# A change to a kernel

A Trainium2 kernel in Tile. Each change is traced through the code before it is run; then its result is given, and at the end why.

## The inputs

From the reference program:

~~~python
D_MODEL = 1024
BATCH = 1
SEQ = 512
DEPTH = 2
GRID_W = 64
CTX_LEN = 256
MLA_HEADS = 4
MLA_Q_RANK = 256
MLA_KV_RANK = 128
MLA_NOPE = 128
MLA_ROPE = 64
MLA_V = 128
MLA_SCALE = (MLA_NOPE + MLA_ROPE) ** -0.5
Q_BLOCK = 128
ROPE_BASE = 10000.0
ML_HEADS = 4
ML_DH = 64
ML_W = ML_HEADS * ML_DH
ML_CHUNK = 128
LRU_W = 256
LRU_BLOCKS = 4
LRU_BD = LRU_W // LRU_BLOCKS
CONV_W = 4
CONV_LEFT = 2
LRU_C = 8.0
D_FF = 4 * D_MODEL
EPS = 1e-6
MLA_IN = MLA_Q_RANK + MLA_KV_RANK + MLA_ROPE
ML_IN = 4 * ML_W + 4 * ML_HEADS
LRU_IN = 2 * LRU_W
D_IN = MLA_IN + ML_IN + LRU_IN
MIX_W = MLA_HEADS * MLA_V + ML_W + LRU_W
kernel_name = "hymba_style_mla_mlstm_rglru_diffusion_trunk"
_drawn_inputs = setup_inputs
def setup_inputs(seed: int = 0) -> dict:
    key = jax.random.key(seed)
    ks = jax.random.split(key, 24)
    L = DEPTH
    nrm = lambda k, shape, s: jax.random.normal(k, shape, jnp.float32) * s
    gk = jax.random.split(ks[11], 4)
    f_bias = jnp.linspace(3.0, 6.0, ML_HEADS, dtype=jnp.float32)
    ml_gate_bias = jnp.concatenate([
        nrm(gk[0], (L, ML_HEADS), 0.1),
        f_bias + nrm(gk[1], (L, ML_HEADS), 0.1),
        nrm(gk[2], (L, ML_HEADS), 0.1),
        f_bias + nrm(gk[3], (L, ML_HEADS), 0.1)], axis=-1)
    a0 = jax.random.uniform(ks[18], (L, 2, LRU_W), jnp.float32, minval=0.9, maxval=0.999)
    return {
        "x": nrm(ks[0], (BATCH, SEQ, D_MODEL), 1.0),
        "c": nrm(ks[1], (BATCH, D_MODEL), 1.0),
        "ctx": nrm(ks[2], (BATCH, CTX_LEN, D_MODEL), 1.0),
        "c_ctx": nrm(ks[3], (D_MODEL,), 1.0),
        "w_mod": nrm(ks[4], (L, D_MODEL, 6 * D_MODEL), 0.5 * D_MODEL ** -0.5),
        "b_mod": nrm(ks[5], (L, 6 * D_MODEL), 0.02),
        "w_in": nrm(ks[6], (L, D_MODEL, D_IN), D_MODEL ** -0.5),
        "mla_g_q": 1.0 + nrm(ks[7], (L, MLA_Q_RANK), 0.1),
        "mla_w_uq": nrm(ks[8], (L, MLA_Q_RANK, MLA_HEADS * (MLA_NOPE + MLA_ROPE)), MLA_Q_RANK ** -0.5),
        "mla_g_kv": 1.0 + nrm(ks[9], (L, MLA_KV_RANK), 0.1),
        "mla_w_ukv": nrm(ks[10], (L, MLA_KV_RANK, MLA_HEADS * (MLA_NOPE + MLA_V)), MLA_KV_RANK ** -0.5),
        "ml_gate_bias": ml_gate_bias,
        "lru_conv_w": nrm(ks[12], (L, CONV_W, LRU_W), CONV_W ** -0.5),
        "lru_conv_b": nrm(ks[13], (L, LRU_W), 0.02),
        "lru_w_a": nrm(ks[14], (L, 2, LRU_BLOCKS, LRU_BD, LRU_BD), LRU_BD ** -0.5),
        "lru_b_a": nrm(ks[15], (L, 2, LRU_W), 0.02),
        "lru_w_x": nrm(ks[16], (L, 2, LRU_BLOCKS, LRU_BD, LRU_BD), LRU_BD ** -0.5),
        "lru_b_x": nrm(ks[17], (L, 2, LRU_W), 0.02),
        "lru_lam": jnp.log(a0) - jnp.log1p(-a0),
        "w_out": nrm(ks[19], (L, MIX_W, D_MODEL), MIX_W ** -0.5),
        "w_ff1": nrm(ks[20], (L, D_MODEL, D_FF), D_MODEL ** -0.5),
        "w_ff2": nrm(ks[21], (L, D_FF, D_MODEL), D_FF ** -0.5),
        "final_g": 1.0 + nrm(ks[22], (D_MODEL,), 0.1),
    }
def setup_inputs(seed=0):
    import zlib
    import numpy as np
    out = dict(_drawn_inputs(seed))
    spreads = {}
    factors = {'mla_g_q': 8.0, 'mla_g_kv': 6.301, 'lru_conv_b': 4.437, 'lru_b_a': 31.519, 'lru_b_x': 8.0}
    for name, (base, spread) in spreads.items():
        noise = np.random.default_rng([zlib.crc32(name.encode()), seed]).standard_normal(out[name].shape)
        drawn = base * np.exp(spread * noise) if base else spread * noise
        out[name] = __import__('jax').numpy.asarray(drawn.astype(out[name].dtype))
    for name, factor in factors.items():
        out[name] = (out[name] * factor).astype(out[name].dtype)
    return out
~~~

## The kernel

This version passes the check below. Parts that the changes do not touch are left out, as marked.

~~~python
from contextlib import ExitStack
import numpy as np
import concourse.bass as bass
import concourse.tile as tile
from concourse import mybir
from concourse._compat import with_exitstack
F32 = mybir.dt.float32
F32R = mybir.dt.float32r
I32 = mybir.dt.int32
AF = mybir.ActivationFunctionType
OP = mybir.AluOpType
AX = mybir.AxisListType
PSUM = bass.MemoryType.PSUM
L = 2
D = 1024
NK = 8
SEQ = 512
CTX = 256
T = CTX + SEQ
NB = T // 128
NF = 32
FB = 4
NMR = 5
PACE = {"gates": (1.0, 0.79), "lru": (0.67, 0.86), "mod": (1.76, 0.0), "ml": (1.21, 0.73),
        "tail": (1.5, 1.05), "ybc": (3.0, 3.28), "att": (1.0, 0.91), "dot5": (5.58, 0.0), "dot": (7.44, 0.0),
        "inter": (1.2, 1.2), "scores": (1.02, 1.2), "products": (1.0, 1.0), "outputs": (0.33, 0.39),
        "lru0": (0.75, 1.57), "gates0": (3.9, 3.0), "queries": (0.6, 1.0)}
EPS = 1e-6
H = 4
NOPE = 128
ROPE = 64
VD = 128
QR = 256
KVR = 128
SCALE = (NOPE + ROPE) ** -0.5
DH = 64
GRID_W = 64
NEG = -1e30
COL_CONVW, COL_CONVB, COL_BA, COL_BX = 0, 8, 10, 14
COL_GQ, COL_GKV, COL_GB, COL_BMOD = 18, 20, 21, 22
NCOL_L = 70
# ... lines 42 to 49 stand in the diff
PO = 1024 - T
@with_exitstack
def trunk_kernel(ctx, tc, ins, out, dbg=None):
    nc = tc.nc
    dma = nc.sync.dma_start
    act = nc.scalar.activation
    V = nc.vector
    mm = nc.tensor.matmul
    const = ctx.enter_context(tc.tile_pool(name="const", bufs=1))
    wp = ctx.enter_context(tc.tile_pool(name="wp", bufs=3))
    sl = ctx.enter_context(tc.tile_pool(name="sl", bufs=1))
    sp = ctx.enter_context(tc.tile_pool(name="sp", bufs=2))
# ... lines 62 to 71 stand in the diff
        n = int(np.prod(shape))
        names = "abcd"[:len(shape)]
        return t[:, :n].rearrange(f"p ({' '.join(names)}) -> p {' '.join(names)}",
                                  **{c: v for c, v in zip(names[1:], shape[1:])})
    def ps2(name="p2"):
        return pp.tile([128, 1024], F32, tag="p2", bufs=3, name=name)
    def ps1(name="p1"):
        return pp.tile([128, 512], F32, tag="p1", bufs=2, name=name)
    def dump(key, ap):
        if dbg is not None and key in dbg:
            dma(dbg[key], ap)
    ident = const.tile([128, 128], F32, name="ident")
    dma(ident, ins["cst"][:, CST_ID:CST_ID + 128])
# ... lines 85 to 93 stand in the diff
    nhalf = const.tile([128, 24], F32, name="nhalf")
    nc.any.memset(nhalf, -0.5)
    fold = const.tile([128, 2], F32, name="fold")
    V.reduce_sum(fold, ident.rearrange("p (j r) -> p r j", j=4)[:, 0:2], axis=AX.X)
    def col(l, c):
        return cols[:, l * NCOL_L + c:l * NCOL_L + c + 1]
    def run(g):
        for _ in g:
            pass
    def chain(*gens):
        for g in gens:
            yield from g
# ... lines 106 to 111 left out
    def weave(*gens):
        at = [[0.0, i, g] for i, g in enumerate(gens)]
        while any(e[2] is not filler for e in at):
            e = min(at)
            c = next(e[2], None)
            if c is None:
                at.remove(e)
            else:
# ... lines 120 to 126 stand in the diff
        nc.scalar.copy(hi, raw)
        V.tensor_tensor(lo, raw, hi.bitcast(F32), op=OP.subtract)
        return hi, lo
    def split_act(src, a, b, tag, name, shape=None, tag2=None, after=None):
        hi = slot(tag, name + "h", F32R, shape)
        lo = slot(tag2 or tag, name + "l", F32R, shape)
        h, w = (hi[:, a:b], lo[:, a:b]) if shape is None else (hi, lo)
        i0 = nc.scalar.copy(h, src)
        i1 = V.tensor_tensor(w, src, h.bitcast(F32), op=OP.subtract)
        if after is not None:
            after["last"] = i0, i1
        return hi, lo
    PASSES = ((0, 0), (0, 1), (1, 0))
# ... lines 140 to 142 left out
    def dense(ps, wk, rk, segs, M=128, po=PO):
        n = len(wk)
        for k in range(n):
            for i, (a, b) in enumerate(PASSES):
                for t0, t1 in segs:
                    mm(ps[:M, po + t0:po + t1], wk[k][a], rk[k][b][:, t0:t1],
                       start=(k == 0 and i == 0), stop=(k == n - 1 and i == 2))
            yield 1e-3 * (segs[-1][1] - segs[0][0]) * 1.3
# ... lines 151 to 154 left out
    class Norm:
        def __init__(self, segs, n, name):
            self.segs, self.n, self.name = segs, n, name
            self.acc = None
        def add(self, c, segs=None):
# ... lines 160 to 178 left out
        def spread(self, seg, ps, y):
            for i in range((seg[1] - seg[0]) // 128):
                mm(ps[:, 128 * i:128 * i + 128], y[:, i:i + 1].to_broadcast([128, 128]), ident, start=True, stop=True)
            return ps[:, :seg[1] - seg[0]]
        def rinv(self, seg):
            return self.spread(seg, *self.columns(seg))
    cs = const.tile([128, NK, 32], F32, name="cs")
    nc.gpsimd.memset(cs, 0.0)
    act(cs[:, :, 0:2], cols[:, COL_C:COL_C + 16].rearrange("p (k r) -> p k r", r=2), AF.Silu)
    modv = [const.tile([128, 6, NK, 2], F32, name=f"mod{l}") for l in range(L)]
# ... lines 189 to 202 stand in the diff
            nc.tensor.transpose(pt[:, 128 * hh:128 * hh + 128], st[:, 128 * hh:128 * hh + 128], ident)
        b0 = l * NCOL_L + COL_BMOD + v * NK
        for hh in range(2):
            o = modv[l][:, v].rearrange("p (j e) r -> p e j r", e=2)[:, hh]
            i0 = pt[:, 128 * hh:128 * hh + 128].rearrange("p (j r) -> p j r", j=4)[:, :, 0:2]
            i1 = cols[:, b0:b0 + NK].rearrange("p (j e) -> p e j", e=2)[:, hh].unsqueeze(2).to_broadcast([128, 4, 2])
            V.tensor_tensor(o, i0, i1, op=OP.add)
        if v in (1, 4):
            V.tensor_scalar(modv[l][:, v], modv[l][:, v], 1.0, None, op0=OP.add)
        yield pace
    def mod_rows(rows):
# ... lines 214 to 240 stand in the diff
    def mod_load(j, tags):
        ws = []
        for k in range(NK):
            ws.append(slot(next(tags), "modw", shape=[2, 256]))
            dma(ws[k], ins["w_mod"][128 * k:128 * k + 128].rearrange("p (v c) -> p v c", c=D)[:, 0:2, 256 * j:256 * j + 256])
        return ws
    def mod_block(j, ws):
# ... lines 248 to 254 stand in the diff
            for h in range(2):
                o = 4 * v + 2 * h
                mm(pt[:, o:o + 2], st[:, v, h], fold, start=True, stop=True)
        b = cols[:, COL_BMOD:COL_BMOD + 2 * NK].rearrange("p (v m) -> p v m", v=2)[:, :, 2 * j:2 * j + 2]
        o = modv[0][:, 0:2, 2 * j:2 * j + 2]
        V.tensor_tensor(o, pt[:, 0:8].rearrange("p (v h r) -> p v h r", v=2, r=2),
                        b.unsqueeze(3).to_broadcast([128, 2, 2, 2]), op=OP.add)
# ... lines 262 to 266 left out
    def modulate(l, v, s, rinv, chunks, u):
        r, Q = cond(s), slice(*s)
        for k in chunks:
# ... lines 270 to 272 left out
            hi, lo = u[k]
            act(hi[:, Q], xn[:, Q], AF.Identity, bias=shift)
            V.scalar_tensor_tensor(lo[:, Q], xn[:, Q], shift, hi[:, Q].bitcast(F32), op0=OP.add, op1=OP.subtract)
    class Modulated:
        EARLY = 4
        def __init__(self, l, v, segs, norm):
            self.l, self.v, self.segs, self.norm = l, v, segs, norm
# ... lines 280 to 286 left out
        def finish(self, first):
            s, e = self.segs
            modulate(self.l, self.v, s, self.rinv, range(self.EARLY, NK), self.u)
            for k in range(NK):
                if k == 4:
                    y = self.norm.columns(e)
                if k == 6:
                    rinv = self.norm.spread(e, *y)
                    modulate(self.l, self.v, e, rinv, (0,), self.u)
                first.step(s, k)
            for k in range(NK):
                if k:
                    modulate(self.l, self.v, e, rinv, (k,), self.u)
                first.step(e, k)
                yield 2e-3 * (e[1] - e[0])
    class Output:
        def __init__(self, segs, norm):
            self.segs, self.norm = segs, norm
# ... lines 305 to 316 left out
        def finish(self):
            s, e = self.segs
            y = self.norm.columns(e)
            for k in self.rest:
                self.chunk(s, self.rinv, k)
            rinv = self.norm.spread(e, *y)
            for k in range(NK):
                self.chunk(e, rinv, k)
    def gated_add(l, v, m, ps, segs, po=PO):
# ... lines 326 to 330 left out
    def wchunks(hl):
        return [(hl[0][:, k], hl[1][:, k]) for k in range(NK)]
    def out_proj(l, y, sweeps, norm, after):
        early = after.early()
        for i, segs in enumerate(sweeps):
# ... lines 336 to 345 left out
    class First:
        def __init__(self, wks, rk, Ms):
            self.wks, self.rk, self.Ms = wks, rk, Ms
            self.ps = [ps2("first") for _ in wks]
        def step(self, s, k):
            for ps, wk, M in zip(self.ps, self.wks, self.Ms):
                for i, (a, b) in enumerate(PASSES):
                    mm(ps[:M, PO + s[0]:PO + s[1]], wk[k][a][:, :M], self.rk[k][b][:, s[0]:s[1]],
                       start=(k == 0 and i == 0), stop=(k == NK - 1 and i == 2))
    def in_chunk(l, u, c, segs, got, M=128):
        w = wchunks(split_raw(ins["w_inc"][l, c], [128, NK, 128]))
        ps = ps2("inp")
        yield from dense(ps, [(a[:, :M], b[:, :M]) for a, b in w], u, segs, M)
        got(ps)
    def in_gates(l, u, z):
        z["kg"] = slot("z", "kg")
        z["spare"] = [slot("lx", "xp", shape=[SB // 4]) for _ in range(2)]
        z["xb"] = [t[:, :T + 6] for t in z["spare"]]
        for xp in z["xb"]:
            nc.any.memset(xp[:, 0:2], 0.0)
            nc.any.memset(xp[:, CTX + 2:CTX + 5], 0.0)
            nc.any.memset(xp[:, T + 5:T + 6], 0.0)
# ... lines 368 to 374 stand in the diff
                    dma(raw[c][:, 2 * j:2 * j + 2], ins["w_inc"][l, c, :, 2 * j:2 * j + 2])
            def split(j):
                for c in range(3):
                    r, h, o = [t[c][:, 2 * j:2 * j + 2] for t in (raw, hi, lo)]
                    nc.scalar.copy(h, r)
                    nc.gpsimd.tensor_tensor(o, r, h.bitcast(F32), op=OP.subtract)
            z["load"], z["split"] = load, split
            w = [wchunks(t) for t in zip(hi, lo)]
        first = First(w, u, [80, 128, 128])
        yield first
        act(z["kg"][:80], first.ps[0][:80, PO:], AF.Identity, bias=col(l, COL_GB)[:80])
        for xp, ps in zip(z["xb"], first.ps[1:]):
# ... lines 387 to 414 left out
    def in_mla(l, u, z, t0):
# ... lines 416 to 427 left out
        for c in range(2):
            def got(ps):
                norm.add(ps[:, PO:])
                g = col(l, COL_GQ + c)
                hi, lo = slot("z", "cqh", F32R), slot("z", "cql", F32R)
# ... lines 433 to 438 left out
        for s in lat:
            b = slice(s[0] // 128, s[1] // 128)
            _, y = norm.columns(s)
# ... lines 442 to 445 left out
    def in_outgates(l, u, z, t0):
# ... lines 447 to 449 left out
        for c in range(2):
            yield from in_chunk(l, u, 7 + c, lat,
                                lambda ps: act(z["o"][c][:, t0:], ps[:, PO + t0:], AF.Tanh, scale=0.5))
            z["gates"] += 1
        for c in range(2):
            def got(ps):
                g = slot("aw", "gelu")
                act(g[:, t0:], ps[:, PO + t0:], AF.Gelu_apprx_tanh)
                V.tensor_tensor(z["gb"][c][:, t0:], z["gb"][c][:, t0:], g[:, t0:], op=OP.mult)
# ... lines 459 to 465 stand in the diff
        V.tensor_scalar(t[:, 0], lam, -1.0, None, op0=OP.mult)
        V.tensor_tensor(t[:, 1], t[:, 0], lam, op=OP.max)
        act(t[:, 1], t[:, 1], AF.Exp, scale=-1.0)
        V.tensor_scalar(t[:, 2], t[:, 1], 2.0, None, op0=OP.add)
        V.reciprocal(t[:, 2], t[:, 2])
# ... lines 471 to 484 left out
        for c in range(2):
# ... lines 486 to 497 left out
            sg, sp_ = {}, {}
            for d in range(2):
                for g in range(2):
# ... lines 501 to 503 left out
                    st = slot("ls", "sig", shape=[SB // 4])
# ... lines 505 to 526 left out
            late = act(wv[1], wv[1], AF.Sqrt, scale=-1.0)
# ... lines 528 to 530 left out
            hs = []
# ... lines 532 to 545 left out
    def ml_gates(l, z):
# ... lines 547 to 561 left out
        V.scalar_tensor_tensor(lf, fg, 0.0, lf, op0=OP.min, op1=OP.subtract)
# ... lines 563 to 584 left out
        V.tensor_tensor(r, bb, m, op=OP.subtract)
# ... lines 586 to 618 left out
        for d in range(2):
            end = st2[0:R, 127:T:128] if d == 0 else st2[0:R, 0:T:128]
            for p in range(2):
                for j in range(2):
                    hh = 32 * d + 2 * p + j
# ... lines 624 to 632 left out
    def mlstm(l, z, t0):
        b0 = t0 // 128
# ... lines 635 to 639 left out
        for c in range(2):
# ... lines 641 to 643 left out
            t = view(z["spare"][2 + c], None)
            nc.scalar.copy(t, pt[:, PO:])
            kT.append(t)
            yield 1.3
        order = [list(range(NB)), [1, 0, 5, 4, 3, 2]]
        C = [view(t, [NB, 2, DH + 1]) for t in z["spare"][4:6]]
        for p in range(2):
            for d in range(2):
                nc.any.memset(C[p][:, order[d][0], d], 0.0)
# ... lines 653 to 659 stand in the diff
                                    colt[0][:, b, o:o + 2].unsqueeze(2).to_broadcast([128, 2, DH + 1]), op=OP.mult)
                pk = ps1("kvs")
                for p in range(2):
                    for j in range(2):
                        hh = 2 * p + j
                        mm(pk[64 * j:64 * j + 64, 128 * p:128 * p + DH + 1],
                           z["kt"][p][:, b, 64 * j:64 * j + 64], vw[:, hh], start=True, stop=True)
                for p in range(2):
                    kv = pk[:, 128 * p:128 * p + DH + 1]
# ... lines 669 to 674 left out
        nbl = NB - b0
        hsum = [view(t, [NB, 2, DH]) for t in z["spare"][0:2]]
        lat = BOTH if b0 == 0 else LAT
        B = slice(b0, NB)
        sT, nd = {}, {}
        def weights(h, d, w):
            w["w"] = wT = slot("aw", "wT")
# ... lines 682 to 688 stand in the diff
            sT[h] = ps2("sT")
            for b in range(b0, NB):
                bs = slice(128 * b, 128 * b + 128)
                mm(sT[h][:, PO + 128 * b:PO + 128 * b + 128], kT[p][hp, bs], z["q"][p][hp, bs], start=True, stop=True)
# ... lines 693 to 699 stand in the diff
                for b in range(a, a + n):
                    mm(pi[:, 130 * (b - a):130 * (b - a) + 130], z["q"][p][hp, 128 * b:128 * b + 128], C[p][hp, b],
                       start=True, stop=True)
                pv = pi[:, :130 * n].rearrange("p (b d c) -> p b d c", d=2, c=DH + 1)
                for d in range(2):
                    V.tensor_tensor(nd[h, d][:, a:a + n], pv[:, :, d],
                                    colt[1][:, a:a + n, 32 * d + h:32 * d + h + 1].to_broadcast([128, n, DH + 1]),
# ... lines 707 to 727 left out
        def finish(p):
            ms = sp.tile([128, NB, 2], F32, tag="hms", bufs=2, name="hms")
            sq = slot("aw", "hsq", shape=[NB, 2, DH])
            act(sq[:, B], hsum[p][:, B], AF.Square)
            V.reduce_sum(ms[:, B], sq[:, B], axis=AX.X)
            V.tensor_scalar(ms[:, B], ms[:, B], 4.0 / DH, 4.0 * EPS, op0=OP.mult, op1=OP.add)
            ri = rsqrt(ms[:, B].rearrange("p b h -> p (b h)"), nbl * 2).rearrange("p (b h) -> p b h", h=2)
            yield PACE["tail"][l]
            for j in range(2):
                V.tensor_tensor(hsum[p][:, B, j], hsum[p][:, B, j], ri[:, :, j:j + 1].to_broadcast([128, nbl, DH]),
                                op=OP.mult)
                yield 0.4
            yield from until(lambda: z["gates"] > p and (p == 0 or z["qk"]))
            pt = ps2("hT")
            for b in range(b0, NB):
                nc.tensor.transpose(pt[:, PO + 128 * b:PO + 128 * b + 128],
                                    hsum[p][:, b].rearrange("p h d -> p (h d)"), ident)
            V.scalar_tensor_tensor(z["o"][p][:, t0:], z["o"][p][:, t0:], 1.0, pt[:, PO + t0:], op0=OP.add, op1=OP.mult)
            dump(f"yB{p}.{l}", z["o"][p])
            yield 1.3
        steps = [(h, d, {}) for h in range(H) for d in range(2)]
# ... lines 749 to 774 left out
    def mla_keys(l, z):
        kr, sw = [view(t, None) for t in z["spare"][6:8]]
        kg = z["kg"]
        for g in range(2):
            gdma(kr[64 * g:64 * g + 64], kg[0:64])
        for g in range(4):
            gdma(sw[32 * g:32 * g + 32, CTX:], kg[32 * (1 - g % 2):32 * (1 - g % 2) + 32, CTX:])
# ... lines 782 to 790 stand in the diff
            ps = ps1("wc")
            for h in range(H):
                mm(ps[:, KVR * h:KVR * h + KVR], wn[:, h, 128 * c:128 * c + 128], wk[:, h], start=True, stop=True)
            nc.scalar.copy(wc[0][:, c], ps)
            V.tensor_tensor(wc[1][:, c], ps, wc[0][:, c].bitcast(F32), op=OP.subtract)
        wr = split_raw(ins["w_uqr"][l], [128, 1024])
        z["qr"] = []
        def rotary(p):
            x0, x1 = ps2("qrp"), ps2("qrp")
            yield from dense(x0, [wsl(wr, 256 * c + 128 * p) for c in range(2)], z["cq"], lat)
            yield from dense(x1, [wsl(wr, 512 + 256 * c + 128 * p) for c in range(2)], z["cq"], LAT)
# ... lines 802 to 809 stand in the diff
                t = slot("u", "qr", F32R)
                nc.scalar.copy(t[a, t0:], xr[a, t0:])
                V.tensor_tensor(t[b, t0:], xr[a, t0:], t[a, t0:].bitcast(F32), op=OP.subtract)
                z["qr"].append(t)
        def latent(h):
            ps = ps2("qkp")
            yield from dense(ps, [wsl((wc[0][:, c], wc[1][:, c]), KVR * h) for c in range(2)], z["cq"], lat)
            z["qk"].append(split_act(ps[:, PO + t0:], t0, T, "uuzz"[h], "qk", after=z))
        def tokens():
            pt = ps2("ckvT")
            for b in range(NB):
                nc.tensor.transpose(pt[:, PO + 128 * b:PO + 128 * b + 128], z["ckv"][:, 128 * b:128 * b + 128], ident)
            z["ckvT"] = split_act(pt[:, PO:], 0, T, "u", "ckvT")
            z["ckvn"] = split_act(z["ckv"], 0, T, "u", "ckv")
# ... lines 824 to 831 stand in the diff
            yield 1.0
        yield from chain(latent(0), rotary(0), tokens(), latent(1), rotary(1), keys(), latent(2), latent(3))
# ... lines 834 to 840 stand in the diff
        def scores(b):
            h, qs, nkey = b["h"], b["qs"], b["nkey"]
            qb = qs.start // 128
            ks = [sg for sg in BOTH if sg[1] <= nkey]
            S = ps2("S")
            for i, (wa, ra) in enumerate(PASSES):
                for a, e in ks:
                    mm(S[:, PO + a:PO + e], z["qk"][h][wa][:, qs], ckv[ra][:, a:e], start=(i == 0), stop=False)
# ... lines 849 to 903 left out
        for i in range(n + 2):
# ... lines 905 to 907 left out
            yield from until(lambda: not z["spare"])
            if 0 <= i - 1 < n:
                transpose(blocks[i - 1])
                yield 1.2 * blocks[i - 1]["nkey"] / T
            if 0 <= i - 2 < n and blocks[i - 2]["qi"] == 1:
                values(blocks[i - 2])
                yield 1.9 * blocks[i - 2]["nkey"] / T + blocks[i - 2]["last"]
    def mlp(l, segs, sweeps, mod, norm, after):
        t0 = segs[0][0]
        u = mod.u
        def act2(f, ps):
            t = slot("aw", "hrelu")
            act(t[:, t0:], ps[:, PO + t0:], AF.Relu)
            act(t[:, t0:], t[:, t0:], AF.Square)
            hi = slot("z", "hh", F32R)
            lo = slot("lx" if f % 2 else "ls", "hl", F32R)
# ... lines 924 to 962 stand in the diff
        dma(x[k][:, :CTX], ins["ctxT"][:, k])
        dma(x[k][:, CTX:], ins["xT"][:, k])
        norm.add(x[k])
        mm(ps1("warm"), ident, x[k][:, :512], start=True, stop=True)
    filler = None
    for l in range(L):
        last = l == L - 1
        segs = LAT if last else BOTH
        sweeps = [[s] for s in (HALVES if last else BOTH)]
        t0 = segs[0][0]
        z = {}
        if l == 0:
            modw = {0: mod_load(0, tags)}
            u = new_u()
            g = in_gates(l, u, z)
            first = next(g)
# ... lines 979 to 986 left out
            for j in range(4):
                for s in BOTH:
                    modulate(l, 0, s, rinv[:, s[0]:s[1]], (2 * j, 2 * j + 1), u)
                if j < 2:
                    modw[j + 2] = mod_load(j + 2, tags)
                    z["load"](j + 2)
                for i, (k, s) in enumerate((k, s) for k in (2 * j, 2 * j + 1) for s in BOTH):
                    if j < 3 and i == 1:
                        z["split"](j + 1)
# ... lines 996 to 1007 stand in the diff
        run(chain(*side))
        def ybc():
            y = [split_act(t[:, t0:], t0, T, tg, "yBC") for t, tg in zip(z["o"] + z["gb"], "zzzz")]
            for mp in range(NK // 2):
                with tc.issue_after(z["last"][0].ins), tc.issue_after(z["last"][1].ins):
                    w = split_raw(ins["w_outc"][l, 1, mp], [128, 2, 4, 128])
                for mi in range(2):
                    for s in segs:
                        ps = ps1("outp")
                        yield from dense(ps, [(w[0][:, mi, j], w[1][:, mi, j]) for j in range(4)], y, [s], po=-s[0])
                        gated_add(l, 2, 2 * mp + mi, ps, [s], po=-s[0])
        run(weave(chain(in_mla(l, u, z, t0), in_outgates(l, u, z, t0), slow(mla_queries(l, z, t0), PACE["queries"][l]),
                        slow(attention(l, z, t0), PACE["att"][l])),
                  chain(slow(mlstm(l, z, t0), PACE["ml"][l]), until(lambda: "yA" in z), slow(ybc(), PACE["ybc"][l]))))
        spans = [s for sw in sweeps for s in sw]
        norm = Norm(segs, D, "n2")
        mod = Modulated(l, 3, spans, norm)
        run(out_proj(l, z["yA"], sweeps, norm, mod))
        dump(f"xmid{l}", x[0])
        norm = Norm(segs, D, "n1")
        after = Output(spans, norm) if last else Modulated(l + 1, 0, spans, norm)
        if l == 0:
            rows = []
            filler = chain(mod_rows(rows), mod_dot(0, 5, PACE["dot5"][0], rows), *[mod_dot(1, v, PACE["dot"][0], rows) for v in range(6)])
        else:
            filler = None
        side = [filler] if filler else []
        run(weave(mlp(l, segs, sweeps, mod, norm, after), *([filler] if filler else [])))
        run(filler or ())
        dump(f"xend{l}", x[0])
    after.finish()
def _layout(i):
    f = np.float32
    A = np.ascontiguousarray
    a = {}
    a["xT"] = A(i["x"][0].T.reshape(NK, 128, SEQ).transpose(1, 0, 2))
# ... lines 1044 to 1048 left out
    cq, ckv, kr = w[:, :, :256], w[:, :, 256:384], w[:, :, 384:448]
# ... lines 1050 to 1061 left out
    rows = lambda w: w.reshape(L, 2, 128, -1).transpose(0, 2, 1, 3).reshape(L, 128, -1)
# ... lines 1063 to 1070 left out
    wl = np.zeros((L, 128, 2, 2, 2, 128), f)
# ... lines 1072 to 1100 left out
    co, si = np.cos(ang).astype(f).T, np.sin(ang).astype(f).T
    k[:, CST_COS:CST_COS + SEQ] = np.tile(co, (4, 1))
    k[:, CST_SIN:CST_SIN + SEQ] = np.concatenate([-si, si, -si, si], axis=0)
    s = np.arange(128)
    k[:, CST_MASK:CST_MASK + 128] = np.where(s[:, None] > s[None, :], NEG, 0)
    k[:, CST_MASK + 128:CST_MASK + 256] = np.where(s[:, None] < s[None, :], NEG, 0)
    a["cst"] = k
    return a
def kernel(**inputs):
# ... lines 1110 to 1116 stand in the diff
    with tile.TileContext(nc) as tc:
        trunk_kernel(tc, aps, out)
    r = run_bass_kernel_spmd(nc, [{f"in_{k}": v for k, v in arrays.items()}], core_ids=[0])
    o = np.asarray(r.results[0]["out_T"])
    return np.ascontiguousarray(o.transpose(1, 0, 2).reshape(D, SEQ).T)[None]
~~~

## The check

Each version is built for the chip and then run in the instruction-level simulator with its race detector on. The run must end, and the outputs must be finite and agree with the reference within bounds. A version can fail by a data race, a semaphore race, a deadlock, NaN or inf, wrong values, a read of memory that it has not written, or a refusal by the build. The simulator fills memory that was never written with NaN and refuses most reads of bytes that still belong to an earlier tile. Tile gives a tile its slot at its first write; tiles of one tag take their slots in the order in which the code first writes them, while other ready work may be reordered; a deadlock over slots is found when the kernel is built.

## Change 1, to the kernel above

~~~diff
--- before.py
+++ after.py
@@ -42,8 +42,10 @@
 COL_FG = L * NCOL_L
 COL_C = COL_FG + 8
 NCOLS = COL_C + 16
-CST_ID, CST_COS, CST_SIN, CST_MASK = 0, 128, 128 + SEQ, 128 + 2 * SEQ
+CST_ID, CST_COS, CST_MASK, CST_SIN = 0, 128, 128 + SEQ, 384 + SEQ
 NCST = 1408
+NT, NRAW = 7, 4
+TAGS = (["t"] * NT + ["lx", "ls"] + ["z"] * 3, ["t"] * NT + ["z"])
 BOTH = [(0, CTX), (CTX, T)]
 LAT = [(CTX, T)]
 HALVES = [(CTX, CTX + SEQ // 2), (CTX + SEQ // 2, T)]
@@ -62,10 +64,11 @@
     pp = ctx.enter_context(tc.tile_pool(name="pp", bufs=1, space=PSUM))
     dp = ctx.enter_context(tc.tile_pool(name="dp", bufs=1, space=bass.MemoryType.DRAM))
     gdma = nc.gpsimd.dma_start
-    SLOTS = {"u": 16, "z": 16, "lx": 4, "ls": 4, "aw": 3}
+    SLOTS = {"u": 16, "z": 16, "lx": 4, "ls": 4, "aw": 3, "t": NT}
     SB = 3120
+    NARROW = ("u", "aw", "t")
     def slot(tag, name, dt=F32, shape=None):
-        return view(sl.tile([128, SB // 4], dt, tag=tag, bufs=SLOTS[tag], name=name), shape)
+        return view(sl.tile([128, T if tag in NARROW else SB // 4], dt, tag=tag, bufs=SLOTS[tag], name=name), shape)
     def view(t, shape):
         if shape is None:
             return t[:, :T]
@@ -85,9 +88,6 @@
     cols = const.tile([128, NCOLS], F32, name="cols")
     dma(cols, ins["cols"])
     x = [const.tile([128, T], F32, name=f"x{k}") for k in range(NK)]
-    cst = const.tile([128, NCST - 128], F32, name="cst")
-    cosT, sinT = cst[:, 0:SEQ], cst[:, SEQ:2 * SEQ]
-    mask = cst[:, 2 * SEQ:2 * SEQ + 256].rearrange("p (d t) -> p d t", d=2)
     lams = const.tile([128, L, 4], F32, name="lams")
     ones = const.tile([128, 1], F32, name="ones")
     nc.any.memset(ones, 1.0)
@@ -120,7 +120,7 @@
                 e[0] += c
                 yield c
     def split_raw(src, shape):
-        raw = wp.tile(shape, F32, tag="raw", bufs=3, name="raw")
+        raw = wp.tile(shape, F32, tag="raw", bufs=NRAW, name="raw")
         dma(raw, src)
         hi = wp.tile(shape, F32R, tag="whi", name="whi")
         lo = wp.tile(shape, F32R, tag="wlo", name="wlo")
@@ -189,14 +189,14 @@
     def mod_vec(l, v, pace):
         ps = ps1("modp")
         for k in range(NK):
-            w = wp.tile([128, D], F32, tag="raw", bufs=3, name="modw")
+            w = wp.tile([128, D], F32, tag="raw", bufs=NRAW, name="modw")
             dma(w, ins["w_mod"][k * 128:(k + 1) * 128, v * D:(v + 1) * D])
             for j in range(4):
                 mm(ps[32 * j:32 * j + 32, :256], cs[:, k, :], w[:, 256 * j:256 * j + 256],
                    start=(k == 0), stop=(k == NK - 1))
             if k < NK - 1:
                 yield pace
-        st = sp.tile([128, 256], F32, tag="vw", bufs=2, name="modst")
+        st = slot("t", "modst", shape=[256])
         V.tensor_copy(st, ps[:, :256])
         pt = ps1("modt")
         for hh in range(2):
@@ -214,27 +214,29 @@
         for r in range(2):
             for i in range(2):
                 rows.append(slot("z", "cb", shape=[512]))
-        rows.append(slot("z", "modjunk", shape=[512]))
         for r in range(2):
             for i in range(2):
-                dma(rows[4], ins["crow"][r:r + 1, 512 * i:512 * i + 512].to_broadcast([128, 512]))
-                act(rows[2 * r + i], rows[4], AF.Silu)
+                raw = slot("aw", "crow", shape=[512])
+                dma(raw, ins["crow"][r:r + 1, 512 * i:512 * i + 512].to_broadcast([128, 512]))
+                act(rows[2 * r + i], raw, AF.Silu)
                 yield 1.0
     def mod_dot(l, v, pace, rows):
-        junk = rows[4]
+        conds = range(1 if l == L - 1 and v > 1 else 2)
+        n = len(conds)
         acc = sp.tile([128, NK, 2, 2], F32, tag="modacc", bufs=1, name="modacc")
         for m in range(NK):
-            w = wp.tile([128, D], F32, tag="raw", bufs=3, name="modw")
+            w = wp.tile([128, D], F32, tag="raw", bufs=NRAW, name="modw")
             dma(w, ins["w_modT"][6 * l + v - NMR, m])
-            for r in range(2):
+            junk = slot("aw", "modjunk", shape=[512])
+            for r in conds:
                 for i in range(2):
                     V.scalar_tensor_tensor(junk, w[:, 512 * i:512 * i + 512], 1.0, rows[2 * r + i], op0=OP.mult, op1=OP.mult,
                                            accum_out=acc[:, m, i, r:r + 1])
             yield pace
-        o = modv[l][:, v]
-        V.tensor_tensor(o, acc[:, :, 0], acc[:, :, 1], op=OP.add)
+        o = modv[l][:, v, :, 0:n]
+        V.tensor_tensor(o, acc[:, :, 0, 0:n], acc[:, :, 1, 0:n], op=OP.add)
         b0 = l * NCOL_L + COL_BMOD + v * NK
-        V.tensor_tensor(o, o, cols[:, b0:b0 + NK].unsqueeze(2).to_broadcast([128, NK, 2]), op=OP.add)
+        V.tensor_tensor(o, o, cols[:, b0:b0 + NK].unsqueeze(2).to_broadcast([128, NK, n]), op=OP.add)
         if v in (1, 4):
             V.tensor_scalar(o, o, 1.0, None, op0=OP.add)
         yield pace
@@ -248,7 +250,7 @@
         ps = ps1("modp")
         for k in range(NK):
             mm(ps[32 * (k % 4):32 * (k % 4) + 32], cs[:, k, :], ws[k], start=(k < 4), stop=(k >= 4))
-        st = sp.tile([128, 2, 2, 128], F32, tag="nd", bufs=2, name="modst")
+        st = slot("t", "modst", shape=[2, 2, 128])
         V.tensor_copy(st, ps.rearrange("p (v h c) -> p v h c", v=2, h=2))
         pt = ps1("modt")
         for v in range(2):
@@ -368,7 +370,7 @@
         if l:
             w = [wchunks(split_raw(ins["w_inc"][l, c], [128, NK, 128])) for c in range(3)]
         else:
-            raw, hi, lo = [[wp.tile([128, NK, 128], dt, tag=t, bufs=3, name=t) for _ in range(3)]
+            raw, hi, lo = [[wp.tile([128, NK, 128], dt, tag=t, bufs=NRAW if t == "raw" else 3, name=t) for _ in range(3)]
                            for t, dt in (("raw", F32), ("whi", F32R), ("wlo", F32R))]
             def load(j):
                 for c in range(3):
@@ -459,7 +461,7 @@
                 dump(f"yC{c}.{l}", z["gb"][c])
             yield from in_chunk(l, u, 5 + c, lat, got)
     def lru(l, z, t0):
-        wl = wp.tile([128, 2, 2, 2, 128], F32, tag="raw", bufs=3, name="lruw")
+        wl = wp.tile([128, 2, 2, 2, 128], F32, tag="raw", bufs=NRAW, name="lruw")
         dma(wl, ins["w_lru"][l])
         lam = lams[:, l]
         t = sp.tile([128, 6, 4], F32, tag="lrus", bufs=1, name="lrus")
@@ -653,7 +655,7 @@
         for i in range(NB - 1):
             for d in range(2):
                 b, nb = order[d][i], order[d][i + 1]
-                vw = sp.tile([128, H, DH + 1], F32, tag="vw", bufs=2, name="vw")
+                vw = slot("t", "vw", shape=[H, DH + 1])
                 for p in range(2):
                     o = 64 + 32 * d + 2 * p
                     V.tensor_tensor(vw[:, 2 * p:2 * p + 2], z["vt"][p][:, b],
@@ -682,7 +684,7 @@
             gdma(wT[:, t0:], r[d, h:h + 1, t0:].to_broadcast([128, T - t0]))
             for b in range(b0, NB):
                 V.scalar_tensor_tensor(wT[:, 128 * b:128 * b + 128], wT[:, 128 * b:128 * b + 128], ccol(0, 0, d, h, b),
-                                       mask[:, d], op0=OP.add, op1=OP.add)
+                                       z["mask"][:, d], op0=OP.add, op1=OP.add)
             act(wT[:, t0:], wT[:, t0:], AF.Exp)
         def scores(h):
             p, hp = h // 2, slice(64 * (h % 2), 64 * (h % 2) + 64)
@@ -693,7 +695,7 @@
         def inter(h):
             p, hp = h // 2, slice(64 * (h % 2), 64 * (h % 2) + 64)
             for d in range(2):
-                nd[h, d] = sp.tile([128, NB, DH + 1], F32, tag="nd", bufs=2, name="nd")
+                nd[h, d] = slot("t", "nd", shape=[NB, DH + 1])
             for a in range(b0, NB, 3):
                 n = min(3, NB - a)
                 pi = ps1("pi")
@@ -782,9 +784,9 @@
         z["krsw"] = kr, sw
     def mla_queries(l, z, t0):
         lat = BOTH if t0 == 0 else LAT
-        wn = wp.tile([128, H, QR], F32, tag="raw", bufs=3, name="raw")
+        wn = wp.tile([128, H, QR], F32, tag="raw", bufs=NRAW, name="raw")
         dma(wn, ins["w_uqn"][l])
-        wk = wp.tile([128, H, KVR], F32, tag="raw", bufs=3, name="raw")
+        wk = wp.tile([128, H, KVR], F32, tag="raw", bufs=NRAW, name="raw")
         dma(wk, ins["w_uk"][l])
         wc = [wp.tile([128, 2, H * KVR], F32R, tag=t, name=t) for t in ("whi", "wlo")]
         for c in range(2):
@@ -802,8 +804,8 @@
             xr, sw = slot("aw", "xr"), slot("aw", "sw")
             if t0 == 0:
                 nc.scalar.copy(xr[:, :CTX], x0[:, PO:PO + CTX])
-            V.tensor_tensor(sw[:, CTX:], x1[:, PO + CTX:], sinT, op=OP.mult)
-            V.tensor_tensor(xr[:, CTX:], x0[:, PO + CTX:], cosT, op=OP.mult)
+            V.tensor_tensor(sw[:, CTX:], x1[:, PO + CTX:], z["sin"], op=OP.mult)
+            V.tensor_tensor(xr[:, CTX:], x0[:, PO + CTX:], z["cos"], op=OP.mult)
             V.tensor_tensor(xr[:, CTX:], xr[:, CTX:], sw[:, CTX:], op=OP.add)
             for j in range(2):
                 a, b = slice(64 * j, 64 * j + 64), slice(64 - 64 * j, 128 - 64 * j)
@@ -824,8 +826,8 @@
             yield 1.0
         def keys():
             kr, sw = z["krsw"]
-            V.tensor_tensor(sw[:, CTX:], sw[:, CTX:], sinT, op=OP.mult)
-            V.tensor_tensor(kr[:, CTX:], kr[:, CTX:], cosT, op=OP.mult)
+            V.tensor_tensor(sw[:, CTX:], sw[:, CTX:], z["sin"], op=OP.mult)
+            V.tensor_tensor(kr[:, CTX:], kr[:, CTX:], z["cos"], op=OP.mult)
             V.tensor_tensor(kr[:, CTX:], kr[:, CTX:], sw[:, CTX:], op=OP.add)
             z["kr"] = split_act(kr, 0, T, "z", "krhl")
             dump(f"kr.{l}", kr)
@@ -834,7 +836,7 @@
     def attention(l, z, t0):
         lat = BOTH if t0 == 0 else LAT
         ckv, ckvT, kr = z["ckvn"], z["ckvT"], z["kr"]
-        raw = wp.tile([128, 512], F32, tag="raw", bufs=3, name="raw")
+        raw = wp.tile([128, 512], F32, tag="raw", bufs=NRAW, name="raw")
         dma(raw, ins["w_uv"][l])
         wuv = split_act(raw, 0, 512, "u", "wuv")
         z["yA"] = []
@@ -924,39 +926,167 @@
             V.tensor_copy(hi[:, t0:], t[:, t0:])
             V.tensor_tensor(lo[:, t0:], t[:, t0:], hi[:, t0:].bitcast(F32), op=OP.subtract)
             return hi, lo
-        def ff1(f):
-            hs = []
-            if f == 0:
-                first = First([wchunks(split_raw(ins["w_ff1c"][l, i], [128, NK, 128])) for i in range(3)], u, [128] * 3)
-                yield from mod.finish(first)
-                hs = [act2(f, ps) for ps in first.ps]
-            for i in range(len(hs), FB):
-                w = wchunks(split_raw(ins["w_ff1c"][l, f * FB + i], [128, NK, 128]))
-                ps = ps2("ff1")
-                yield from dense(ps, w, u, segs)
-                hs.append(act2(f, ps))
-            h[f] = hs
-        def ff2(f):
+        hN = (T - t0) // 2
+        n1, n2 = slice(t0, t0 + hN), slice(t0 + hN, T)
+        late = slice(t0, T)
+        def first_group():
+            first = First([wchunks(split_raw(ins["w_ff1c"][l, i], [128, NK, 128])) for i in range(3)], u, [128] * 3)
+            yield from mod.finish(first)
+            h[0] = [act2(0, ps) for ps in first.ps]
+            w = wchunks(split_raw(ins["w_ff1c"][l, 3], [128, NK, 128]))
+            ps = ps2("ff1")
+            yield from dense(ps, w, u, segs)
+            h[0].append(act2(0, ps))
+        KH = NK // 2
+        right = {}
+        def combine(k, tags):
+            sums = []
+            for c in (k, KH + k):
+                t = slot("aw", "usum")
+                V.tensor_tensor(t[:, late], u[c][0][:, late].bitcast(F32), u[c][1][:, late].bitcast(F32), op=OP.add)
+                sums.append(t)
+            a, b = sums
+            for o, i0, i1 in ((a[:, n1], a[:, n2], a[:, n1]), (a[:, n2], b[:, n2], a[:, n2]),
+                              (b[:, n2], b[:, n2], a[:, n1]), (b[:, n1], b[:, n1], b[:, n2])):
+                V.tensor_tensor(o, i0, i1, op=OP.subtract)
+            def split(src, hl):
+                nc.scalar.copy(hl[0], src)
+                V.tensor_tensor(hl[1], src, hl[0].bitcast(F32), op=OP.subtract)
+                return hl
+            wide = [slot(next(tags), "t42", F32R) for _ in range(2)]
+            split(b[:, late], [t[:, late] for t in wide])
+            if t0 == 0:
+                if k % 2 == 0:
+                    right["t3"] = [slot(next(tags), "t3", F32R) for _ in range(2)]
+                t3 = [t[:, hN * (k % 2):hN * (k % 2) + hN] for t in right["t3"]]
+                t1 = [t[:, n2] for t in u[k]]
+            else:
+                t3, t1 = [t[:, 0:hN] for t in u[k]], [t[:, 0:hN] for t in u[KH + k]]
+            split(a[:, n2], t3)
+            right[k] = {"b11": [t[:, n1] for t in u[k]], "b21": [t[:, n1] for t in u[KH + k]],
+                        "b22": [t[:, n2] for t in u[KH + k]], "t1": t1, "t2": [t[:, n2] for t in wide],
+                        "t3": t3, "t4": [t[:, n1] for t in wide]}
+            return lambda: split(a[:, n1], t1)
+        class Halves:
+            def __init__(self):
+                self.n = 0
+            def of(self, src):
+                if self.n % 2 == 0:
+                    self.hl = [wp.tile([128, 2, KH, 128], F32R, tag=t, name=t) for t in ("whi", "wlo")]
+                hi, lo = [t[:, self.n % 2] for t in self.hl]
+                self.n += 1
+                nc.scalar.copy(hi, src)
+                V.tensor_tensor(lo, src, hi.bitcast(F32), op=OP.subtract)
+                return hi, lo
+        halves = Halves()
+        def pair(c):
+            raws = []
+            for i in range(2):
+                raws.append(wp.tile([128, 2, KH, 128], F32, tag="raw", bufs=NRAW, name="raw"))
+                dma(raws[i], ins["w_ff1c"][l, c + i].rearrange("p (h k) m -> p h k m", h=2))
+            (a11, a12), (a21, a22) = [[r[:, 0], r[:, 1]] for r in raws]
+            p, q = ps2("str"), ps1("strq")
+            X, Y, Z = p[:, :hN], p[:, 512:512 + hN], q[:, :hN]
+            def product(dst, w, name, first, last):
+                hl = halves.of(w)
+                for k in range(KH):
+                    for i, (a, b) in enumerate(PASSES):
+                        mm(dst, hl[a][:, k], right[k][name][b], start=first and k == 0 and i == 0,
+                           stop=last and k == KH - 1 and i == 2, skip_group_check=True)
+                return KH * 1.3e-3 * hN
+            def squares(t, done):
+                act(t[:, late], t[:, late], AF.Square)
+                hi, lo = slot("z", "hh", F32R), slot("lx" if done % 2 else "ls", "hl", F32R)
+                nc.scalar.copy(hi[:, late], t[:, late])
+                V.tensor_tensor(lo[:, late], t[:, late], hi[:, late].bitcast(F32), op=OP.subtract)
+                return hi, lo
+            cost = product(X, a11, "b11", True, False)
+            ta = slot("aw", "hrelu")
+            nc.scalar.copy(ta[:, n1], X)
+            yield cost
+            cost = product(Y, a12, "b21", True, True)
+            V.tensor_tensor(ta[:, n1], ta[:, n1], Y, op=OP.add)
+            s3 = wp.tile([128, KH, 128], F32, tag="s3", bufs=1, name="s3")
+            V.tensor_tensor(s3, a11, a21, op=OP.subtract)
+            V.tensor_tensor(a21, a21, a22, op=OP.add)
+            yield cost
+            cost = product(Z, a21, "t1", True, False)
+            V.tensor_tensor(a11, a21, a11, op=OP.subtract)
+            yield cost
+            cost = product(X, a11, "t2", False, False)
+            nc.scalar.copy(ta[:, n2], X)
+            yield cost
+            cost = product(X, s3, "t3", False, False)
+            tb = slot("aw", "hrelu")
+            nc.scalar.copy(tb[:, n2], X)
+            V.tensor_tensor(tb[:, n2], tb[:, n2], Z, op=OP.add)
+            V.tensor_tensor(a12, a12, a11, op=OP.subtract)
+            yield cost
+            cost = product(X, a22, "t4", False, True)
+            act(tb[:, n2], tb[:, n2], AF.Relu)
+            act(tb[:, n1], X, AF.Relu)
+            h[c + 1] = squares(tb, 1)
+            yield cost
+            cost = product(Z, a12, "b22", False, True)
+            V.tensor_tensor(ta[:, n2], ta[:, n2], Z, op=OP.add)
+            act(ta[:, late], ta[:, late], AF.Relu)
+            h[c] = squares(ta, 0)
+            yield cost
+        def down(f, sgs, units):
             early = after.early()
-            for n, sg in enumerate(sweeps if f == NF // FB - 1 else [segs]):
+            for n, sg in enumerate(sgs):
                 for mp in range(NK // 2):
                     w = split_raw(ins["w_ff2c"][l, f, mp], [128, 2, FB, 128])
                     for mi in range(2):
                         m = 2 * mp + mi
                         ps = ps2("ff2")
-                        yield from dense(ps, [(w[0][:, mi, i], w[1][:, mi, i]) for i in range(FB)], h[f], sg)
+                        order = (0, 1, 3, 2)
+                        yield from dense(ps, [(w[0][:, mi, i], w[1][:, mi, i]) for i in order],
+                                         [h[f * FB + i] for i in order], sg)
                         gated_add(l, 5, m, ps, sg)
                         if n and mp:
                             next(early, None)
                         if f == NF // FB - 1:
                             norm.add(x[m], sg)
+                        if units is not None:
+                            units.append(m)
+        def steps(g, n):
+            for _ in range(n):
+                yield next(g)
+        def chunks(g, units, n):
+            while len(units) < n and (c := next(g, None)) is not None:
+                yield c
         h = {}
-        yield from ff1(0)
-        for f in range(1, NF // FB):
-            yield from ff1(f)
-            yield from ff2(f - 1)
-            del h[f - 1]
-        yield from ff2(NF // FB - 1)
+        tags = iter(TAGS[l])
+        yield from first_group()
+        h.update(enumerate(h.pop(0)))
+        todo = [combine(k, tags) for k in range(KH)]
+        for f in todo:
+            f()
+        G = NF // FB
+        one = pair(FB)
+        yield from steps(one, 4)
+        for f in range(1, G):
+            units, two = [], pair(f * FB + 2)
+            g = down(f - 1, [segs], units)
+            for i in range(3):
+                yield from chunks(g, units, i + 1)
+                yield from steps(one, 1)
+            if f < G - 1:
+                yield from chunks(g, units, NK + 1)
+                yield from steps(two, 4)
+                one = pair((f + 1) * FB)
+                for i in range(3):
+                    yield from chain(steps(one, 1), steps(two, 1))
+                yield from steps(one, 1)
+            else:
+                yield from steps(two, 4)
+                for i in range(3):
+                    yield from chain(chunks(g, units, 4 + i), steps(two, 1))
+                yield from chunks(g, units, NK + 1)
+            for i in range(FB):
+                del h[(f - 1) * FB + i]
+        yield from down(G - 1, sweeps, None)
     tags = iter(["z"] * 13 + ["ls"] * 4 + ["lx"] * 2 + ["z"] * 13)
     norm = Norm([(0, T)], D, "n1")
     for k in range(NK):
@@ -996,12 +1126,15 @@
                         mod_block(j + 1, modw[j + 1])
                     first.step(s, k)
             dma(lams, ins["lams"])
-            dma(cst, ins["cst"][:, 128:])
         else:
             u = after.u
             g = in_gates(l, u, z)
             run(after.finish(next(g)))
         run(g)
+        ca, cb = slot("t", "cst"), slot("t", "cst", shape=[SEQ])
+        dma(ca, ins["cst"][:, CST_COS:CST_COS + T])
+        dma(cb, ins["cst"][:, CST_SIN:CST_SIN + SEQ])
+        z["cos"], z["mask"], z["sin"] = ca[:, 0:SEQ], ca[:, SEQ:].rearrange("p (d t) -> p d t", d=2), cb
         filler = chain(*[mod_vec(0, v, PACE["mod"][0]) for v in range(2, 5)]) if l == 0 else None
         side = [filler] if filler else []
         run(weave(in_kvq(l, u, z, t0), slow(ml_gates(l, z), PACE["gates"][l]), slow(lru(l, z, t0), PACE["lru"][l]), *side))
@@ -1110,7 +1243,7 @@
     import concourse.bacc as bacc
     from concourse.bass_utils import run_bass_kernel_spmd
     arrays = _layout({k: np.asarray(v) for k, v in inputs.items()})
-    nc = bacc.Bacc("TRN2", target_bir_lowering=False, num_devices=1)
+    nc = bacc.Bacc("TRN2", target_bir_lowering=False, num_devices=1, dynamic_dma_scratch_size=2048)
     aps = {k: nc.dram_tensor(f"in_{k}", v.shape, mybir.dt.from_np(v.dtype), kind="ExternalInput").ap()
            for k, v in arrays.items()}
     out = nc.dram_tensor("out_T", (128, NK, SEQ), F32, kind="ExternalOutput").ap()
~~~

### Trace

1. Hunks in order.
- Constants: `cst` columns become ID 0, COS 128, MASK 640, SIN 896; `NT, NRAW = 7, 4`; `TAGS`.
- `slot`: new tag "t" (7 slots); "u", "aw", "t" narrow from 780 to 768 columns.
- Const tile `cst` removed.
- Every "raw" tile: `bufs` 3 to 4.
- `modst`, `vw`, `nd` move from `sp` to "t".
- `mod_rows`/`mod_dot`: `raw`, `junk` from "aw"; one condition only for layer 1, v>1.
- `mask`, `sinT`, `cosT` become `z[...]`, loaded per layer into two "t" slots.
- `mlp`: ff1 becomes a Strassen-Winograd product (`combine`, `pair`), PSUM "p2"/"p1", tag "s3".
- `dynamic_dma_scratch_size=2048`.

2. Constants. SIN ends at 896+512=1408=NCST. `ca` takes 128:896, cos then mask, 768 columns; `_layout` uses the names. The DMAs follow `run(g)`, ahead of `mlstm` and `mla_queries`, so the bytes are written before the reads.

3. Narrow slots. New views with a shape: `nd` 6×65=390, `vw` 260, 512, all under 768; `ca` takes exactly 768. The printed `SB // 4` shapes use "lx" and "ls", still wide.

4. SBUF per partition. Growth: "t" 7×3072=21504, fourth raw 4096, `s3` 2048; 27648. Freed: `cst` 5120, "nd" 2×2048, "vw" about 2100, narrowing 19×64 (padded slots), one "z" unchanged; about 12500. Net about 15100 against 14336 released from the 16 KiB scratch. New sum: `sl` 49152+49920+12480+12480+9216+21504=154752 (wide slots padded to 3136: +384); `wp` 16384+12288+12288+2048=43008; `x` 24576; ident, cols, cs, modv, small tiles about 3200. Total about 225900 against about 227200, leaving about 1300 bytes for the rest of `sp`, most of whose lines are left out. The old layout by the same count left about 2000 and fitted, so the remainder is at most about 2000 but not shown below 1300. The sum cannot be closed. The Trainium skill, "Debugging Trainium Hangs", ties descriptor overflow to that carveout; whether `gdma` fits 2048 bytes the Trainium skill does not say.

5. `mod_dot` with n=1. Is column 1 of `modv[1][:, v]` read for v>1? In layer 1 `segs=LAT` and `HALVES` feed rows 2 to 5, so only latent tokens use them; v=0,1 keep both. `cond` is left out; column 0 must be the latent one. `acc` is read only at `0:n`, all written by `accum_out`.

6. Algebra of `combine`. With a=B1x, b=B2x, sequentially: a[n1]=B12−B11=T1; a[n2]=B22−B12=T3; b[n2]=B22−T1=T2; b[n1]=B21−T2=−T4. `a`,`b` are written over `late`=n1∪n2 first. In-place outputs coincide exactly with an input.

7. Algebra of `pair`. X=P1; ta[n1]=P1+P2=C11. s3=A11−A21, a21=S1, Z=P5, a11=S1−A11=S2. X=P1+S2·T2=U2, copied to ta[n2]. X+=S3·T3=U3; tb[n2]=U3+P5=C22. a12=A12−S2=S4. X+=A22·(B21−T2)=U3−P4=C21. Z=P5+S4·B22, ta[n2]=U2+P5+P3=C12. `halves.of` splits a11 and a12 before they are overwritten; tile dependencies order it. tb belongs to chunk c+1, ta to c. All four blocks are right.

8. Overwrites of `u`. t0=0 (hN=384): `t1` lands in `u[k][:, n2]`=B12, which no product reads; b11 is n1. t0=256 (hN=256): `t3`, `t1` land in 0:256, outside `late`. Writing F32R from ScalarE and VectorE matches `split_act`. `first_group` readers precede these writes.

9. PSUM. `p` spans two banks: X in the first, Y at 512 in the second, Z in its own tile; hN≤512. The Trainium skill, "PSUM — Partial Sum Buffer", says `last_mm` has no effect, a synchronised read mid-group is allowed, and a start clears only its own bank. Y's start leaves X's bits; engine reads do not change them. Same-bank pairs across engines are ordered per tile. Each VectorE add has one PSUM input. Live counts: `one` and `two`, or one of them and ff2, give 2 of the 3 "p2"; `one` and `two` give 2 "p1".

10. `TAGS`. Layer 0: wide 8, t3 2×2=4, 12 tags, list has 12. Layer 1: 8 of 8. `ca`,`cb`,`nd` are dead by `mlp`, so seven "t" slots free up.

11. "z", "lx", "ls" in layer 0. "z" long-lived: `rows` 4, `TAGS` 3. Hidden `hi`: group f−1 and group f. For f<7, h[4f+2], h[4f+3] come after `down(f-1)` is exhausted: peak 4+2, later 4; for f=7 up to 8. Total 15 of 16. "lx": one held by a wide tile, three left. `act2(0)` puts all four group-0 `lo` in "ls". Order in `combine`: tags t,t | t,t (t3) | t,t | t,"lx" | "ls","z" (t3) | "z","z". So the `t3` hi tile at k=2 takes "ls".

12. Question: is an "ls" slot free when that tile is first written? `first_group` ends with four `act2(0, ps)` calls, `f % 2 == 0`, so four "ls" tiles; `SLOTS["ls"]=4`. They are released only after `down(0)` reads them. `split(a[:, n2], t3)` at k=2 is the fifth. It can wait for `down(0)`, whose matmuls need only `h[0..3]`, "raw", "whi", "wlo", "p2". Does `down(0)` wait on it through tag order?

13. "aw" order: usum for k=0..3, with `a` of each k held until the deferred lambda in `todo`. Three slots: k=0 takes a0,b0; b0 is released after its split; k=1 a1, b1 in b0's slot needs a0,a1,b1=3; k=2 a2 takes b1's slot; b2 then needs a fourth. a0 is released by `split(a[:, n1], t1)`, coded later but reorderable: `t1` is in `u`, already allocated, and its hazards are only with work coded earlier, such as the reads of `first_group` and `combine(0)`. That frees a0. Filler `junk` tiles are short-lived. No cycle here.

14. Back to "ls". a2 stays held until the t3 split, which waits on `down(0)`. a3 too: its t3 hi shares that tile. b3 passes through the third slot. `ta` of pair(4) then takes the third slot. `steps(one, 4)` runs products b11, b21, t1, t2, none needing t3. Their halves use two whi tiles, released. `down(0)` follows in whi order: chunk 0, then `steps(one,1)` is `product(X, s3, "t3")`, whose whi tile is held until t3 exists, shared with the a22 half. Chunks 1, 2 rotate through the two other slots; product b22 opens a second whi tile, half 0. Its source a12 needs only `a12−a11`, so it is writable, and its matmuls need not wait. Half 1 is the first product of `two`, coded after chunks 3 to 7, so this tile is held until then. One whi slot remains, enough for chunks 3 to 7 serially. "p2": `one`'s p plus two for ff2. "raw": pair(4) holds two, two rotate. `down(0)` can finish.

15. Remaining coupling: the filler, woven in, writes "raw" `modw` tiles whose readers need `junk` from "aw". All three "aw" slots are held (a2, a3, ta) until `down(0)` ends, with `tb` ahead in order. `mod_dot(0, 5)` produces the gate `gated_add(l, 5, ...)` reads, but h's release needs only matmuls; each ff2 `ps` is freed by `gated_add`, though. At pace 5.58×8 that vector finishes near time 50; `first_group` costs about 12+8 units, and `steps(one,4)` 8. So later `junk` tiles come after `ta`, and any `modw` coded during `down(0)` holds a raw slot without a `junk`. Two such fill "raw" and block later ff2 weights; `down(0)` cannot finish, "ls" never frees. `down(0)` lasts about 32 units against paces of 5.6 to 7.4, so several are coded inside it.

16. Weighing. Algebra, PSUM and constants close. Space is tight but unproven. Steps 12 to 15 form a slot cycle in layer 0: t3 waits on "ls", "ls" on `down(0)`, `down(0)` on "raw", "raw" on "aw", "aw" on t3. The build should report a deadlock.

Verdict before the run: it deadlocks (chance of passing: 22 in 100).

### Result

The version deadlocked.

~~~text
DeadlockException: Deadlock detected!
Tile t3_4436 (needed by I-4438, InstTensorCopy from kernel.py::953) is waiting for a slot of tag 'ls' of pool 'sl' (bufs=4); all of that tag's slots are held by hl_4301, hl_4308, hl_4315, hl_4391.
Tile cst_8987 (needed by I-8989, InstDMACopy from kernel.py::1135) is waiting for a slot of tag 't' of pool 'sl' (bufs=7); all of that tag's slots are held by t3_4406, t3_4407, t42_4402, t42_4403, t42_4418, t42_4419, t42_4432.
Tile hrelu_4484 (needed by I-4485, InstTensorCopy from kernel.py::1005) is waiting for a slot of tag 'aw' of pool 'sl' (bufs=3); all of that tag's slots are held by usum_4424, usum_4440, usum_4442.
Tile raw_4637 (needed by I-4638, InstDMACopy from kernel.py::124) is waiting for a slot of tag 'raw' (without tag= or offset=, a tile's tag is its name) of pool 'wp' (bufs=4); all of that tag's slots are held by modw_4521, modw_4568, modw_4616, raw_4462.
If the tiles on a line above must be live at the same time, raise bufs= for their tag or give some of them another tag.
  line 1250, in kernel: with tile.TileContext(nc) as tc:
~~~

## Trying a fix

Step 12 found it: `t3_4436` lacks an "ls" slot behind `hl_4301`, `hl_4308`, `hl_4315` and `hl_4391`. Alternating `act2` tags frees two. The cut wait also moves `down(0)` earlier: its first `gated_add` comes near 28.2, before `mod_dot(0, 5)` writes near 48.6; pace 2.8 gives 26.4.

~~~diff
--- before.py
+++ after.py
@@ -23,5 +23,5 @@
 NMR = 5
 PACE = {"gates": (1.0, 0.79), "lru": (0.67, 0.86), "mod": (1.76, 0.0), "ml": (1.21, 0.73),
-        "tail": (1.5, 1.05), "ybc": (3.0, 3.28), "att": (1.0, 0.91), "dot5": (5.58, 0.0), "dot": (7.44, 0.0),
+        "tail": (1.5, 1.05), "ybc": (3.0, 3.28), "att": (1.0, 0.91), "dot5": (2.8, 0.0), "dot": (7.44, 0.0),
         "inter": (1.2, 1.2), "scores": (1.02, 1.2), "products": (1.0, 1.0), "outputs": (0.33, 0.39),
         "lru0": (0.75, 1.57), "gates0": (3.9, 3.0), "queries": (0.6, 1.0)}
@@ -933,9 +933,9 @@
             first = First([wchunks(split_raw(ins["w_ff1c"][l, i], [128, NK, 128])) for i in range(3)], u, [128] * 3)
             yield from mod.finish(first)
-            h[0] = [act2(0, ps) for ps in first.ps]
+            h[0] = [act2(i, ps) for i, ps in enumerate(first.ps)]
             w = wchunks(split_raw(ins["w_ff1c"][l, 3], [128, NK, 128]))
             ps = ps2("ff1")
             yield from dense(ps, w, u, segs)
-            h[0].append(act2(0, ps))
+            h[0].append(act2(1, ps))
         KH = NK // 2
         right = {}
~~~

Group 0 then holds two slots each of "ls" and "lx"; with one `TAGS` tile and one `pair(FB)` result each, both reach four of four. The usum tiles drain, so "aw" and "raw" move again. The gate is written before its first read. In the last group the last pair's results take the slots of the `TAGS` tiles, which its products "t3" and "t4" read last, so both tags stay at four without waiting for `down(6)`. Space in SBUF, the left-out `cond` and the accuracy of the new product stay open. Chance of passing: 70 in 100.

The patched version passed the check.

The patched version keeps the new product and its tile tags, and the two `act2` edits take away the full "ls" tag that the message names; it was not run on a chip. The two `act2` edits and the pace edit passed together, and neither was tested alone. That the first `gated_add` reads the gate of `mod_dot(0, 5)` rests on its call, for its body is left out. No wait was cut: change 1 itself codes the first down projection earlier, after four steps of `pair(FB)` in place of `ff1(1)`. Given up: all "lx" slots free of group 0, and `mod_dot(0, 5)` spread at 5.58.

## Why change 1 failed

The rule comes from the check's description: a tile needs a free slot of its tag at its first write, and tiles of one tag are first written in code order. The earlier kernel also put group 0 wholly in "ls". What protected it was that `mlp` next asked for "ls" in `ff1(2)`, coded after `ff2(0)`, the reader that frees those slots. Change 1 asks for a fifth "ls" tile in `combine`, before `down(0)` is coded, and a weight load of `down(0)` finds "raw" held by three `modw` tiles and a tile of `pair(FB)`. The `modw` tiles wait for `junk` tiles in "aw", behind `ta`, and the usum tiles that hold "aw" wait for the fifth tile.

On a chip. The build stops while the instructions are being ordered, so no program exists and nothing reaches a chip.

The trace in hindsight. Steps 11, 12 and 15 decided it.

Step 14 is false in several places. "b3 passes through the third slot": its "z" targets queue behind the lo tile of `t3`. "two whi tiles, released": product "t2" needs those targets. "its matmuls need not wait": the `tb` add must read Z first. "`ta` of pair(4) then takes the third slot": the message shows an `hrelu` tile waiting behind three `usum` tiles. "One whi slot remains": the tiles of products "t2", "t3" and "b22" would hold all three. So "`down(0)` can finish" fails; "whi" would likely block it without the filler (not run).

Step 15: "(a2, a3, ta)" should be a2, a3, b3, with `ta` waiting. "Two such fill": three `modw` tiles and raw_4462. "about 12+8 units": `finish` yields for one segment only, at most 8×2e-3×512, so `first_group` costs at most about 8+8. Step 13's "Filler `junk` tiles are short-lived" fails after `ta`: they never get a slot.

Steps 4 and 5 rested on left-out lines. The patched version keeps the slot counts, the scratch size and `conds`, so its pass closes both for the check. Step 15 names the gate that `gated_add(l, 5, ...)` reads and puts its end near 50, but misses that the first `gated_add` is then coded before the gate is written. Whether the old pace of `mod_dot(0, 5)` would have failed was not run.

To carry over. When a change adds a tile to an existing tag, or moves its first write in the code, count that tag's live tiles at the new tile's first write. If the tag is full, follow the tiles queued behind it in every other tag, and test whether the releasing work needs any slot they hold.
